# A change to a kernel

A Trainium2 kernel in raw Bass. Each change is traced through the code before it is run; then its result is given, and at the end why.

## The inputs

From the reference program:

~~~python
D_MODEL = 1024
BATCH = 1
SEQ = 256
DEPTH = 2
MLA_HEADS = 16
MLA_Q_RANK = 384
MLA_KV_RANK = 256
MLA_NOPE = 64
MLA_ROPE = 32
MLA_QK = MLA_NOPE + MLA_ROPE
MLA_V = 64
ROPE_THETA = 10000.0
Q_BLOCK = 128
GLA_HEADS = 4
GLA_DK = D_MODEL // 2 // GLA_HEADS
GLA_DV = D_MODEL // GLA_HEADS
GLA_GATE_RANK = 16
GLA_TAU = 16.0
GLA_CHUNK = 64
PEER_HEADS = 8
PEER_NKEYS = 128
PEER_EXPERTS = PEER_NKEYS * PEER_NKEYS
PEER_QDIM = 128
PEER_HALF = PEER_QDIM // 2
PEER_TOPK = 16
PEER_BLOCK = 128
NORM_EPS = 1e-6
N_MLA = (DEPTH + 1) // 2
N_GLA = DEPTH // 2
DEPTH_2 = 1
CHUNK = 64
D_CONV = 1024
CONV_WIDTH = 3
HEAD_DIM = 64
N_HEADS = 16
D_ATT = N_HEADS * HEAD_DIM
N_GROUPS = 4
EXPERTS_PER_GROUP = 8
N_EXPERTS = N_GROUPS * EXPERTS_PER_GROUP
TOP_K = 2
D_EXPERT = 512
MOE_BLOCK = 256
EPS = 1e-6
SPLITS = (D_CONV, D_CONV, D_CONV, D_ATT, D_ATT, D_ATT, N_HEADS, D_MODEL, D_MODEL)
D_IN_PROJ = sum(SPLITS)
_drawn_inputs = setup_inputs
def setup_inputs(seed=0):
    out = dict(first_inputs(seed))
    for name, value in second_inputs(seed + 1).items():
        if name != "x":
            out[name + "_2"] = value
    return out
def setup_inputs(seed=0):
    import zlib
    import numpy as np
    out = dict(_drawn_inputs(seed))
    spreads = {}
    factors = {'gla_b_g': 3.02, 'conv_b_2': 4.092, 'norm_final_g_2': 2.881}
    for name, (base, spread) in spreads.items():
        noise = np.random.default_rng([zlib.crc32(name.encode()), seed]).standard_normal(out[name].shape)
        drawn = base * np.exp(spread * noise) if base else spread * noise
        out[name] = __import__('jax').numpy.asarray(drawn.astype(out[name].dtype))
    for name, factor in factors.items():
        out[name] = (out[name] * factor).astype(out[name].dtype)
    return out
~~~

## The kernel

This version passes the check below. Parts that the changes do not touch are left out, as marked.

~~~python
import numpy as np
import concourse.bass as bass
from concourse import mybir
from contextlib import ExitStack
P = 128
S, D = 256, 1024
NT = S // P
KD = D // P
BANK = 512
EPS = 1e-6
NEG = -1e30
QR, KVR, ROPE, NOPE, DV = 384, 256, 32, 64, 64
H, QK = 16, NOPE + ROPE
HALF = ROPE // 2
GH, GDK, GDV, GR, CH = 4, 128, 256, 16, 64
TAU = 16.0
PH, PK, NKEYS = 8, 16, 128
NEXP = NKEYS * NKEYS
FH, FD = 16, 64
NG, EPG, NE, F = 4, 8, 32, 512
SLOTS = 64
ROUNDS = S // SLOTS
PAIRS = NE // 2
NW = 3
RU, RV = 8, 8
DIAGS, LEAD = 6, 2
BLK, LAG = 8, 12
AHEAD = LAG
NU = 4 * P
NB = 6
BEFORE = [("mla", 0), ("route", 0)]
BESIDE = [[("mla", 1), ("route", 1)], [("gla", 0), ("route", 2)], [("gla", 1), ("route", 3)], []]
AFTER = [("mix", 0), ("moe", 0)]
STAGES = BEFORE + [key for beside in BESIDE for key in beside] + AFTER
def attention_jobs(t):
    jobs = [f"S{t}_0", f"S{t}_1"]
    for g in range(H // 2):
        jobs.append(f"T{t}_{g}")
        if g + 2 < H // 2:
            jobs.append(f"S{t}_{g + 2}")
        jobs.append(f"O{t}_{g}")
    return jobs
def turned_jobs(t):
    return [f"oT{t}_0", f"oT{t}_1"]
def stage_jobs(stage, v):
    if stage == "mla":
        return (["x0", "x1", "down0", "down1", "cq", "ckv", "q0", "q1", "q2", "kv0", "kv1", "kv2", "kv3"]
                + [f"qT{i}" for i in range(4)] + [f"kT{i}" for i in range(4)] + attention_jobs(v) + turned_jobs(v) + ["out0", "out1"])
    if stage == "route":
        return ["x0", "x1", "q0", "q1"] + [f"s{i}" for i in range(4)]
    if stage == "gla":
        return ["x0", "x1", "q", "k", "v0", "v1", "r0", "r1", "low", "gate", "kd", "at", "kv00", "kv01", "kv10",
                "kv11", "o0", "o1", "oT0", "oT1", "out0", "out1"]
    if stage == "mix":
        return (["x00", "x01", "x10", "x11"]
                + [f"{m}{i}" for m in ("cc", "cu", "cb", "q", "k") for i in range(4)]
                + ["v00", "v01", "v10", "v11", "f"] + [f"{m}{i}" for m in ("gc", "ga") for i in range(4)]
                + attention_jobs(0) + attention_jobs(1) + turned_jobs(0) + turned_jobs(1)
                + [f"yc{i}" for i in range(4)] + [f"ya{i}" for i in range(4)] + ["o00", "o01", "o10", "o11"])
    return ["x00", "x01", "x10", "x11", "r0", "r1", "rank"]
def attention_order(t):
    return [f"m{t}_{g}" for g in range(H // 2)]
def stage_steps(kind, stage, v):
    if kind == "dve":
        if stage == "mla":
            return ["xn", "cos_arg", "lat", "qk"] + attention_order(v) + [f"n{v}", "resid"]
        if stage == "route":
            return ["xn", "shift", "ready"]
        if stage == "gla":
            return ["xn", "abs", "b", "qd", "kd", "at", "state1", "on", "state2", "resid"]
        if stage == "mix":
            return (["xn0", "xn1", "abs", "cum"] + attention_order(0) + attention_order(1)
                    + ["n0", "n1", "convy", "m", "resid"])
        return ["xn0", "xn1", "gshift", "eshift", "picked", "keys"]
    if stage == "mla":
        return ["trig"] + [f"e{v}_{g}" for g in range(H // 2)]
    if stage == "route":
        return ["exp"]
    if stage == "gla":
        return ["exp", "ln", "eb", "ekd"]
    if stage == "mix":
        return ["exp", "ln"] + [f"e{t}_{g}" for t in range(2) for g in range(H // 2)]
    return ["gexp", "eexp"]
def number(lists):
    out, n = {}, 0
    for key in STAGES:
        for name in lists(*key):
            n += 1
            out[key + (name,)] = n
    return out
JOB = number(stage_jobs)
STEP = {kind: number(lambda s, v, kind=kind: stage_steps(kind, s, v)) for kind in ("dve", "act")}
def stage_rows(stage, v):
    if stage == "mla":
        return {"x1": 2, "down0": 4, "down1": 3, "cq": 2, "q0": 1, "q1": 1, "q2": 1, "kv0": 1, "kv1": 1, "kv2": 1,
                "kv3": 10, "qT1": 1, "qT3": 1, "kT1": 1,
                **{f"{m}{v}_{g}": 1 for g in range(H // 2) for m in "TO"}, "out0": 3, "out1": 4}
    if stage == "route":
        return {"x1": 2, "q0": 3, "q1": 2, "s0": 1, "s1": 14, "s3": END[v] - sum(stage_rows(*PARTNER[v]).values()) - 22}
    return {"x1": 2, "q": 3, "k": 3, "v0": 3, "v1": 3, "r0": 3, "r1": 3, "low": 1, "gate": 8, "kd": 1, "at": 1,
            "kv01": 1, "kv11": 3, "o1": 5, "oT1": 1, "out0": 3, "out1": 4}
PARTNER = {1: ("mla", 1), 2: ("gla", 0), 3: ("gla", 1)}
READY = 12
END = {1: P - READY, 2: P - READY - LAG - 1, 3: P - READY - LAG - 1}
def row_targets():
    out, n = [0] * len(JOB), 0
    for g, beside in enumerate(BESIDE):
        n = g * P + LAG + 1 if g else 0
        for key in beside:
            more = stage_rows(*key)
            for name in stage_jobs(*key):
                n += more.get(name, 0)
                out[JOB[key + (name,)] - 1] = n
    return out
ROW_TARGET = row_targets()
class Rows:
    def __init__(self, take):
        self.take, self.n = take, 0
    def one(self):
        self.take(self.n)
        self.n += 1
    def until(self, n):
        while self.n < n:
            self.one()
    def upto(self, job):
        self.until(ROW_TARGET[job - 1])
    def part(self, job, i, n):
        at = ROW_TARGET[job - 2]
        self.until(at + (ROW_TARGET[job - 1] - at) * i // n)
    def close(self, g):
        self.until((g + 1) * P + LAG + (1 if g < 3 else 0))
def stage_pieces(stage, v):
    def two(w, names, c0=0):
        return [(w, c0, BANK, names[0]), (w, c0 + BANK, BANK, names[1])]
    if stage == "mla":
        return ([("attn_gain0", 0, D, "x1"), ("w_down", 0, BANK, "down0"), ("w_down", BANK, QR + KVR + ROPE - BANK, "down1")]
                + [("w_uq", i * BANK, BANK, f"q{i}") for i in range(3)]
                + [("w_ukv", i * BANK, BANK, f"kv{i}") for i in range(4)]
                + two("mla_w_o", ["out0", "out1"]))
    if stage == "route":
        return [(f"ffn_gain{v // 2}", 0, D, "x1")] + two(f"w_query{v // 2}", ["q0", "q1"])
    if stage == "gla":
        return ([("attn_gain1", 0, D, "x1"), ("gla_w_in", 0, BANK, "q"), ("gla_w_in", BANK, BANK, "k")]
                + two("gla_w_in", ["v0", "v1"], 2 * BANK) + two("gla_w_in", ["r0", "r1"], 4 * BANK)
                + [("gla_w_in", 6 * BANK, GR, "low")] + two("gla_w_o", ["out0", "out1"]))
    if stage == "mix":
# ... lines 147 to 154 left out
PIECES = [(key, piece) for key in STAGES for piece in stage_pieces(*key)]
def build(nc, a, out):
    f32, i32, u32 = mybir.dt.float32, mybir.dt.int32, mybir.dt.uint32
    ALU, ACT, AX = mybir.AluOpType, mybir.ActivationFunctionType, mybir.AxisListType
    X = AX.X
    ctx = ExitStack()
    with ctx:
        def sb(name, shape, dt=f32):
            return ctx.enter_context(nc.sbuf_tensor(name, shape, dt))
        def sem(name):
            return ctx.enter_context(nc.semaphore(name))
# ... lines 166 to 170 left out
        before = sb("before", [P, P])
        chunk_causal = sb("chunk_causal", [P, CH])
        iota16 = sb("iota16", [P, PK])
        iota64 = sb("iota64", [P, SLOTS])
        inv_freq = sb("inv_freq", [P, HALF])
        pos_i = sb("pos_i", [P, NT], i32)
        lat_gain = sb("lat_gain", [P, QR + KVR])
        qn_gain = sb("qn_gain", [P, QK])
# ... lines 179 to 181 left out
        w_g2 = sb("w_g2", [GR, GH * GDK])
        sub_keys = sb("sub_keys", [P, 2, NKEYS])
        conv_w = sb("conv_w", [P, 3, KD])
        conv_b = sb("conv_b", [P, KD])
# ... lines 186 to 193 left out
        px = sb("px", [P, 2, D])
        idx = sb("idx", [P, 2, P], i32)
        gate = sb("gate", [P, 2, P])
        hid = sb("hid", [P, P])
# ... lines 198 to 200 left out
        psum = ctx.enter_context(nc.psum_tensor("psum", [P, 8, BANK], f32))
        def carve(region, at, *shape):
            n = int(np.prod(shape))
            v = region[:, at:at + n]
            if len(shape) == 2:
                v = v.rearrange("p (a b) -> p a b", a=shape[0])
            if len(shape) == 3:
                v = v.rearrange("p (a b c) -> p a b c", a=shape[0], b=shape[1])
            return v
        xn = carve(work, 0, D)
        xT = carve(work, 1024, KD, P)
        m_lat, m_cT = carve(work, 2048, QR + KVR + ROPE), carve(work, 2720, 5, P)
# ... lines 213 to 221 left out
        k_V = carve(kept, 4096, NT, D)
        r_S = carve(work, 2048, 2 * PH, NKEYS)
        r_t = carve(work, 2048, PH, PK * PK)
        r_c = carve(work, 4096, PH, PK * PK)
        r_qT = carve(work, 4096, PH, P)
        r_val = carve(work, 6144, 2 * PH, PK)
        r_idx = carve(work, 6400, 2 * PH, PK)
        r_idf = carve(work, 6656, 2 * PH, PK)
        r_best = carve(work, 6912, PH, PK)
        r_pos = carve(work, 7040, PH, PK)
        r_ab = carve(work, 7168, 2, P)
        r_sel = carve(work, 7424, 2, P)
# ... lines 234 to 286 left out
        dve_step = sem("dve_step")
# ... lines 288 to 313 left out
        NCONST = 8
        SMALL_LOADS = 14
        def heads_of(g):
            return [4 * (g // 2) + g % 2, 4 * (g // 2) + g % 2 + 2]
        def job_bank(key, name):
            return psum[:, (JOB[key + (name,)] - 1) % NB, :]
        def piece_source(what, c0, n):
# ... lines 321 to 326 left out
            w = {"w_down": a["mla_w_down"], "w_uq": a["mla_w_uq"], "w_ukv": a["mla_w_ukv"], "mla_w_o": a["mla_w_o"],
                 "gla_w_in": a["gla_w_in"], "gla_w_o": a["gla_w_o"], "w_in_2": a["w_in_2"],
                 "w_conv_out": a["w_conv_out_2"], "w_att_out": a["w_att_out_2"], "w_out": a["w_out_2"],
                 "w_router": a["w_router"]}.get(what)
            if w is None:
                w = a["peer_w_query"][int(what[-1])]
            return w[:, c0:c0 + n].rearrange("(k p) n -> p k n", p=P)
        def piece_view(n):
            _, (what, c0, cols, _) = PIECES[n]
            if "gain" in what:
                return ring[:, n % NW, 0:D]
            k = {"w_uq": QR // P, "w_ukv": KVR // P}.get(what, KD)
            return ring[:, n % NW, 0:k * cols].rearrange("p (k n) -> p k n", k=k)
        def e_slot(s):
            if s < NW:
                base = ring[:, s, :]
            else:
                base = rows[:, (s - NW) * KD * BANK:(s - NW + 1) * KD * BANK]
            if s % 3 == 2:
                return base.rearrange("p (k n) -> p k n", k=F // P)
            return base.rearrange("p (k n) -> p k n", k=KD)
        @block.sync
        def _(sp):
            for t in range(NT):
                sp.dma_start(h[:, t, :], a["x"][t * P:(t + 1) * P, :]).then_inc(loaded, 16)
            for dst, src in ((pos_i[:, :], a["positions"]),
# ... lines 353 to 363 left out
                sp.dma_start(dst, src).then_inc(loaded, 16)
            for n, (key, (what, c0, cols, last)) in enumerate(PIECES):
                if n >= NW:
                    old_key, old = PIECES[n - NW]
# ... lines 368 to 371 left out
            def load_pair(r, i, n):
                for m in range(3):
                    for e in range(2):
                        s = 3 * e + m
                        if r or i:
                            if m < 2:
                                sp.wait_ge(e_gu_filled, 2 * n + m - 1)
                            else:
                                sp.wait_ge(e_y_filled, 2 * n)
                        w = (a["w_e_gate_2"], a["w_e_up_2"], a["w_e_down_2"])[m]
                        src = w[bass.ds(2 * i + e, 1), :, :].rearrange("e (k p) n -> p (e k) n", p=P)
                        sp.dma_start(e_slot(s), src).then_inc(e_w[s], 16)
            for i in range(PAIRS):
                load_pair(0, i, i)
            sp.wait_ge(dve_step, STEP["dve"][("moe", 0, "keys")])
            most = sp.value_load(e_cnt_i[0:1, 0:1], min_val=0, max_val=S)
            for r in range(1, ROUNDS):
# ... lines 389 to 392 left out
            sp.dma_start(out.rearrange("(t p) d -> p t d", p=P), e_out).then_inc(stored, 16)
            sp.wait_ge(stored, 16)
        @block.gpsimd
        def _(pool):
            pool.memset(ident[:], 0.0)
            pool.memset(causal, 0.0)
            pool.memset(ones[:], 1.0)
            pool.memset(before[:], 1.0)
            pool.memset(chunk_causal[:], 1.0)
            for j in range(HALF):
                pool.memset(inv_freq[:, j:j + 1], float(np.float32(10000.0) ** np.float32(-j / HALF)))
            pool.iota(iota16[:], [[1, PK]], base=0, channel_multiplier=0, allow_small_or_imprecise_dtypes=True)
            pool.iota(iota64[:], [[1, SLOTS]], base=0, channel_multiplier=0, allow_small_or_imprecise_dtypes=True)
            pool.memset(zeros, 0.0).then_inc(const_ready, 1)
            pool.wait_ge(const_ready, 1)
            pool.affine_select(out=ident[:], in_=ident[:], compare_op=ALU.not_equal, fill=1.0, base=0,
                               pattern=[[-1, P]], channel_multiplier=1)
            pool.affine_select(out=causal, in_=causal, compare_op=ALU.is_ge, fill=-NEG, base=0,
                               pattern=[[-1, P]], channel_multiplier=1)
            pool.affine_select(out=before[:], in_=before[:], compare_op=ALU.is_gt, fill=0.0, base=0,
                               pattern=[[1, P]], channel_multiplier=-1)
            second = rows[:, 0:CH]
            pool.affine_select(out=chunk_causal[:], in_=chunk_causal[:], compare_op=ALU.is_ge, fill=0.0, base=0,
                               pattern=[[1, CH]], channel_multiplier=-1)
            pool.affine_select(out=second, in_=ones[:, 0:CH], compare_op=ALU.is_ge, fill=0.0, base=CH,
                               pattern=[[1, CH]], channel_multiplier=-1).then_inc(const_ready, 1)
            pool.wait_ge(const_ready, 2)
            pool.affine_select(out=second, in_=second, compare_op=ALU.is_ge, fill=0.0, base=-CH,
                               pattern=[[0, CH]], channel_multiplier=1).then_inc(const_ready, 1)
            pool.wait_ge(const_ready, 3)
            pool.tensor_tensor(chunk_causal[:], chunk_causal[:], second, ALU.add).then_inc(const_ready, 1)
            def fetch_u(n):
                g, r = n // P, n % P
                if r == 0:
                    pool.wait_ge(dve_step, STEP["dve"][("route", g, "ready")])
                if n >= RU:
                    pool.wait_ge(u_used, n - RU + 1)
                pool.indirect_dma_start(out=u_rows[:, n % RU, :], out_offset=None, in_=a["peer_u"][g // 2],
                                        in_offset=bass.IndirectOffsetOnAxis(ap=idx[:, g % 2, r:r + 1], axis=0)
                                        ).then_inc(u_here[n % RU], 16)
            def fetch_v(n):
                g, r = n // P, n % P
                if n >= RV:
                    pool.wait_ge(v_used, n - RV + 1)
                pool.indirect_dma_start(out=v_rows[:, n % RV, :], out_offset=None, in_=a["peer_v"][g // 2],
                                        in_offset=bass.IndirectOffsetOnAxis(ap=idx[:, g % 2, r:r + 1], axis=0)
                                        ).then_inc(v_here[n % RV], 16)
            for n in range(NU + AHEAD):
                if n < NU:
                    fetch_u(n)
                if n >= AHEAD:
                    fetch_v(n - AHEAD)
        @block.vector
        def _(dve):
            links = [0]
            def link(ins):
                links[0] += 1
                ins.then_inc(dve_link, 1)
                dve.wait_ge(dve_link, links[0])
            def V(name, key):
                dve.sem_inc(dve_step, 1)
                done_names.append(key + (name,))
            done_names = []
            V_ = nc.vector
            last_got = [0]
            def got(key, name):
                last_got[0] = JOB[key + (name,)]
                rows_done.upto(last_got[0] - 1)
                dve.wait_ge(emptied, last_got[0])
            def act_got(key, name, job):
                rows_done.upto(JOB[key + (job,)])
                dve.wait_ge(act_step, STEP["act"][key + (name,)])
            def part(i, n):
                rows_done.part(last_got[0], i, n)
            def rstd(col, n, count):
                s = small[:, col:col + n]
                link(V_.tensor_scalar(s, s, 1.0 / count, EPS, ALU.mult, ALU.add))
                y, half = small[:, 80:80 + n], small[:, 100:100 + n]
                link(V_.tensor_scalar(half.bitcast(i32), s.bitcast(i32), 1, None, ALU.logical_shift_right))
                link(V_.tensor_scalar(y.bitcast(i32), half.bitcast(i32), -1.0, float(0x5f3759df), ALU.mult, ALU.add))
                for _ in range(4):
                    link(V_.scalar_tensor_tensor(half, y, -0.5, y, ALU.mult, ALU.mult))
                    link(V_.tensor_tensor(half, half, s, ALU.mult))
                    link(V_.scalar_tensor_tensor(y, half, 1.5, y, ALU.add, ALU.mult))
                link(V_.tensor_copy(s, y))
            def norm(src, dst, gain):
                link(V_.tensor_tensor_reduce(out=dst, in0=src, in1=src, scale=1.0, scalar=0.0, op0=ALU.mult,
                                             op1=ALU.add, accum_out=small[:, 0:1]))
                rstd(0, 1, D)
                link(V_.scalar_tensor_tensor(dst, src, small[:, 0:1], gain, ALU.mult, ALU.mult))
            piece = [0]
            def gain_piece():
                n = next(i for i in range(piece[0], len(PIECES)) if "gain" in PIECES[i][1][0])
                piece[0] = n + 1
                dve.wait_ge(weights[n % NW], 16 * (n // NW + 1))
                return piece_view(n)
            def attend(key, t, Sb, scale):
                w = (t + 1) * P
                for g in range(H // 2):
# ... lines 492 to 497 left out
                    bank = job_bank(key, f"S{t}_{g}")[:, 0:2 * w].rearrange("p (a w) -> p a w", a=2)
                    link(V_.scalar_tensor_tensor(s, bank, -scale, mask[:, 2 * P - w:].unsqueeze(1).to_broadcast([P, 2, w]),
                                                 ALU.mult, ALU.add))
                    link(V_.tensor_reduce(low, s, X, ALU.min))
                    V(f"m{t}_{g}", key)
            def divide(key, t, o):
                got(key, f"O{t}_7")
                den = small[:, 128 + H * t:128 + H * (t + 1)]
                o3 = o.rearrange("p (h d) -> p h d", h=H)
                link(V_.reciprocal(den, den))
                link(V_.tensor_tensor(o3, o3, den.unsqueeze(2).to_broadcast([P, H, DV]), ALU.mult))
                V(f"n{t}", key)
            def mla(t):
                key = ("mla", t)
                norm(h[:, t, :], xn, gain_piece())
                V("xn", key)
                tr, pf = m_trig, small[:, 16:17]
                ang, kk = tr[:, 0, :], tr[:, 1, :]
                link(V_.tensor_copy(pf, pos_i[:, t:t + 1]))
                link(V_.tensor_scalar(ang, inv_freq[:], pf, None, ALU.mult))
                link(V_.tensor_scalar(kk, ang, float(1 / (2 * np.pi)), 0.0, ALU.mult, ALU.add))
                ki = tr[:, 2, :].bitcast(i32)
                link(V_.tensor_copy(ki, kk))
                link(V_.tensor_copy(kk, ki))
                c1 = 6.28125
                c2 = float(np.float32(2 * np.pi - c1))
                c2h = float(np.round(c2 * 2 ** 21) / 2 ** 21)
                for c in (c1, c2h, float(2 * np.pi - c1 - c2h)):
                    link(V_.scalar_tensor_tensor(ang, kk, -c, ang, ALU.mult, ALU.add))
                lim = 3.1415925
                link(V_.tensor_scalar(tr[:, 3, :], ang, float(np.pi / 2), None, ALU.add))
                link(V_.tensor_scalar(kk, tr[:, 3, :], float(np.pi), float(-2 * np.pi), ALU.is_gt, ALU.mult))
                link(V_.tensor_tensor(kk, kk, tr[:, 3, :], ALU.add))
                link(V_.tensor_scalar(tr[:, 0:2, :], tr[:, 0:2, :], lim, -lim, ALU.min, ALU.max))
                V("cos_arg", key)
                got(key, "down1")
                for c, (o, n) in enumerate(((0, QR), (QR, KVR))):
                    link(V_.tensor_tensor_reduce(out=m_q.rearrange("p h d -> p (h d)")[:, 0:n], in0=m_lat[:, o:o + n], in1=m_lat[:, o:o + n],
                                                 scale=1.0, scalar=0.0, op0=ALU.mult, op1=ALU.add,
                                                 accum_out=small[:, 2 + c:3 + c]))
                    rstd(2 + c, 1, n)
                    link(V_.scalar_tensor_tensor(m_lat[:, o:o + n], m_lat[:, o:o + n], small[:, 2 + c:3 + c],
                                                 lat_gain[:, o:o + n], ALU.mult, ALU.mult))
                    part(c + 1, 3)
                V("lat", key)
                got(key, "kv3")
                link(V_.tensor_copy(m_k[:, :, NOPE:QK], m_lat[:, QR + KVR:].unsqueeze(1).to_broadcast([P, H, ROPE])))
                act_got(key, "trig", "x1")
                sin = m_trig[:, 2, :].unsqueeze(1).to_broadcast([P, H, HALF])
                cos = m_trig[:, 3, :].unsqueeze(1).to_broadcast([P, H, HALF])
                for i, (x, g) in enumerate(((m_q, qn_gain), (m_k, kn_gain))):
                    ss = small[:, 20:20 + H]
                    link(V_.tensor_tensor(m_sq, x, x, ALU.mult))
                    part(5 * i + 1, 10)
                    link(V_.tensor_reduce(ss, m_sq, X, ALU.add))
                    part(5 * i + 2, 10)
                    rstd(20, H, QK)
                    part(5 * i + 3, 10)
                    link(V_.tensor_tensor(x, x, ss.unsqueeze(2).to_broadcast([P, H, QK]), ALU.mult))
                    part(5 * i + 4, 10)
                    link(V_.tensor_tensor(x, x, g[:].unsqueeze(1).to_broadcast([P, H, QK]), ALU.mult))
                    x1, x2 = x[:, :, NOPE:NOPE + HALF], x[:, :, NOPE + HALF:QK]
                    t1, t2, t3, t4 = (m_rope[:, i] for i in range(4))
                    V_.tensor_tensor(t1, x1, cos, ALU.mult)
                    V_.tensor_tensor(t2, x2, sin, ALU.mult)
                    V_.tensor_tensor(t3, x2, cos, ALU.mult)
                    link(V_.tensor_tensor(t4, x1, sin, ALU.mult))
                    V_.tensor_tensor(x1, t1, t2, ALU.subtract)
                    link(V_.tensor_tensor(x2, t3, t4, ALU.add))
                    if i == 0:
                        part(5, 10)
                V("qk", key)
                attend(key, t, m_S, float(QK) ** -0.5)
                divide(key, t, m_o)
                got(key, "out1")
                link(V_.tensor_tensor(h[:, t, :], h[:, t, :], xn, ALU.add))
                V("resid", key)
            def top16(vals, idxs, src):
                link(V_.max(vals[:, 0:8], src))
                link(V_.max_index(idxs[:, 0:8], vals[:, 0:8], src))
                link(V_.match_replace(src, vals[:, 0:8], src, -3e38))
                link(V_.max(vals[:, 8:16], src))
                link(V_.max_index(idxs[:, 8:16], vals[:, 8:16], src))
            def route(v):
                key, b, t = ("route", v), v % 2, v % 2
                if v >= 2:
                    dve.wait_ge(experts_added, v - 1)
                norm(h[:, t, :], px[:, b, :], gain_piece())
                V("xn", key)
                ru, rp = r_idx.bitcast(u32), r_pos.bitcast(u32)
                for i in range(2 * PH):
                    if i % 8 == 0:
                        got(key, f"s{i // 4 + 1}")
                    top16(r_val[:, i, :], ru[:, i, :], r_S[:, i, :])
                    if i < 8:
                        part(i + 1, 8)
                    else:
                        part(i - 7, 22)
                link(V_.tensor_copy(r_idf, ru))
                val = r_val.rearrange("p (h c) k -> p h c k", c=2)
                c4 = r_c.rearrange("p h (a b) -> p h a b", a=PK)
                t4 = r_t.rearrange("p h (a b) -> p h a b", a=PK)
                full = [P, PH, PK, PK]
                link(V_.tensor_tensor(c4, val[:, :, 0, :].unsqueeze(3).to_broadcast(full),
                                      val[:, :, 1, :].unsqueeze(2).to_broadcast(full), ALU.add))
                for i in range(PH):
                    top16(r_best[:, i, :], rp[:, i, :], r_c[:, i, :])
                    part(i + 9, 22)
                gt = gate[:, b, :].rearrange("p (h k) -> p h k", h=PH)
                link(V_.tensor_tensor(gt, r_best, r_best[:, :, 0:1].to_broadcast([P, PH, PK]), ALU.subtract))
                V("shift", key)
                ai = r_ab.bitcast(i32)
                rpi = r_pos.bitcast(i32).rearrange("p h k -> p (h k)")
                link(V_.tensor_scalar(ai[:, 0, :], rpi, 4, None, ALU.logical_shift_right))
                link(V_.tensor_scalar(ai[:, 1, :], rpi, 15, None, ALU.bitwise_and))
                link(V_.tensor_copy(r_sel, ai))
                idf = r_idf.rearrange("p (h c) k -> p h c k", c=2)
                for c in range(2):
                    ab = r_sel[:, c, :].rearrange("p (h k) -> p h k", h=PH)
                    link(V_.tensor_tensor(t4, ab.unsqueeze(3).to_broadcast(full),
                                          iota16[:].unsqueeze(1).unsqueeze(1).to_broadcast(full), ALU.is_equal))
                    part(17 + 3 * c, 22)
                    link(V_.tensor_tensor(t4, t4, idf[:, :, c, :].unsqueeze(2).to_broadcast(full), ALU.mult))
                    part(18 + 3 * c, 22)
                    link(V_.tensor_reduce(r_ab[:, c, :].rearrange("p (h k) -> p h k", h=PH), t4, X, ALU.add))
                    part(19 + 3 * c, 22)
                link(V_.scalar_tensor_tensor(r_sel[:, 0, :], r_ab[:, 0, :], float(NKEYS), r_ab[:, 1, :], ALU.mult, ALU.add))
                link(V_.tensor_copy(idx[:, b, :], r_sel[:, 0, :]))
                act_got(key, "exp", "s3")
                den = small[:, 40:40 + PH]
                link(V_.tensor_reduce(den, gt, X, ALU.add))
                link(V_.reciprocal(den, den))
                link(V_.tensor_tensor(gt, gt, den.unsqueeze(2).to_broadcast([P, PH, PK]), ALU.mult))
                V("ready", key)
            def row(n):
                if n >= P + LAG and (n - LAG) % P == 0:
                    add_experts((n - LAG) // P - 1)
                if n < NU:
                    g, r = n // P, n % P
                    dve.wait_ge(u_here[n % RU], 16 * (n // RU + 1))
                    u = u_rows[:, n % RU, :]
                    V_.tensor_tensor_reduce(out=u, in0=u, in1=px[:, g % 2, :], scale=1.0, scalar=0.0, op0=ALU.mult,
                                            op1=ALU.add, accum_out=hid[:, r:r + 1]).then_inc(u_used, 1)
                n -= LAG - LEAD - BLK
                if n >= BLK and n % BLK == 0 and n <= NU:
                    g, r = (n - BLK) // P, (n - BLK) % P
                    c = slice(r, r + BLK)
                    dve.wait_ge(gelu_ready, n // BLK)
                    V_.tensor_tensor(wgt[:, c], gel[:, c], gate[:, g % 2, c], ALU.mult).then_inc(wgt_ready, 1)
            rows_done = Rows(row)
            def add_experts(g):
                t = g % 2
                dve.wait_ge(v_used, (g + 1) * P)
                V_.tensor_tensor(h[:, t, :], h[:, t, :], psum[:, 6:8, :].rearrange("p a b -> p (a b)"),
                                 ALU.add).then_inc(experts_added, 1)
                dve.wait_ge(experts_added, g + 1)
            def log_sigmoid_abs(z, e):
                link(V_.scalar_tensor_tensor(e, z, -1.0, z, ALU.mult, ALU.max))
            def gla(t):
                key = ("gla", t)
                if t == 0:
                    link(V_.memset(g_state, 0.0))
                norm(h[:, t, :], xn, gain_piece())
                V("xn", key)
                got(key, "gate")
                log_sigmoid_abs(g_z, g_e)
                V("abs", key)
                part(2, 8)
                dve.wait_ge(act_step, STEP["act"][key + ("ln",)])
                link(V_.scalar_tensor_tensor(g_z, g_z, 0.0, g_e, ALU.min, ALU.subtract))
                link(V_.tensor_scalar(g_z, g_z, 1.0 / TAU, None, ALU.mult))
                for hh in range(GH):
                    for c in range(2):
                        cs = slice(c * CH, (c + 1) * CH)
                        last = V_.tensor_tensor_scan(g_b[:, hh, cs], ones[:, 0:CH], g_z[:, hh, cs], 0.0, ALU.mult, ALU.add)
                link(last)
                V("b", key)
                part(5, 8)
                dve.wait_ge(act_step, STEP["act"][key + ("eb",)])
                V_.tensor_tensor(g_qT, g_qT, g_eb, ALU.mult)
                link(V_.tensor_tensor(g_enb, g_kT, g_enb, ALU.mult))
                V("qd", key)
                part(7, 8)
                dve.wait_ge(act_step, STEP["act"][key + ("ekd",)])
                link(V_.tensor_tensor(g_kd, g_kT, g_kd, ALU.mult))
                V("kd", key)
                got(key, "at")
                link(V_.scalar_tensor_tensor(g_at, g_at, 3e38, chunk_causal[:].unsqueeze(1).to_broadcast([P, GH, CH]),
                                             ALU.min, ALU.mult))
                V("at", key)
                got(key, "kv01")
                kv = [x.rearrange("p (h v) -> p h v", h=GH) for x in g_kv]
# ... lines 690 to 695 left out
                o3 = g_o.rearrange("p (h v) -> p h v", h=GH)
                sq = xn.rearrange("p (h v) -> p h v", h=GH)
                ss = small[:, 50:50 + GH]
                link(V_.tensor_tensor(sq, o3, o3, ALU.mult))
                part(1, 5)
                link(V_.tensor_reduce(ss, sq, X, ALU.add))
                part(2, 5)
                rstd(50, GH, GDV)
                part(3, 5)
                link(V_.tensor_tensor(o3, o3, ss.unsqueeze(2).to_broadcast([P, GH, GDV]), ALU.mult))
                link(V_.tensor_tensor(o3, o3, on_gain[:].unsqueeze(1).to_broadcast([P, GH, GDV]), ALU.mult))
                part(4, 5)
                link(V_.tensor_tensor(g_o, g_o, g_r, ALU.mult))
                V("on", key)
# ... lines 710 to 714 left out
                got(key, "out1")
                link(V_.tensor_tensor(h[:, t, :], h[:, t, :], xn, ALU.add))
                V("resid", key)
            def mix(v):
                key = ("mix", 0)
                gain = gain_piece()
                for t in range(NT):
                    if t:
                        got(key, "x01")
                    norm(h[:, t, :], x_xn, gain)
                    V(f"xn{t}", key)
                V_.memset(x_z[:, :, 0:2], 0.0)
                got(key, "cu3")
# ... lines 728 to 733 left out
                got(key, "f")
                link(V_.scalar_tensor_tensor(x_nf_(), x_f[0:FH], -1.0, x_f[0:FH], ALU.mult, ALU.max))
                V("abs", key)
                act_got(key, "ln", "f")
                link(V_.scalar_tensor_tensor(x_f[0:FH], x_f[0:FH], 0.0, x_nf_(), ALU.min, ALU.subtract))
                link(V_.tensor_tensor_scan(x_cum[0:FH, 0:P], ones[0:FH, :], x_f[0:FH, 0:P], 0.0, ALU.mult, ALU.add))
                link(V_.tensor_tensor_scan(x_cum[0:FH, P:S], ones[0:FH, :], x_f[0:FH, P:S], x_cum[0:FH, P - 1:P],
                                           ALU.mult, ALU.add))
                link(V_.tensor_scalar(x_ncum[0:FH], x_cum[0:FH], -1.0, None, ALU.mult))
                V("cum", key)
                attend(key, 0, x_S, 1.0)
# ... lines 745 to 757 left out
            def x_nf_():
                return x_xn[0:FH, 0:S]
# ... lines 760 to 869 left out
        def _(act):
            A_ = nc.scalar
            done_jobs, done_steps, links = [], [], [0]
            def empty(key, name, *moves):
                act.wait_ge(filled, JOB[key + (name,)])
                for dst, src, func, scale, bias in moves:
                    last = A_.activation(dst, src, func, scale=scale, bias=bias) if bias is not None else \
                        A_.activation(dst, src, func, scale=scale)
                last.then_inc(emptied, 1)
                done_jobs.append(key + (name,))
                if name != "gate":
                    rows_done.upto(JOB[key + (name,)])
            def copy(key, name, dst, cols=None, scale=1.0, func=ACT.Copy, parts=P):
                src = job_bank(key, name)
                if cols is not None:
                    src = src[:, 0:cols]
                src = src[0:parts]
                n = len(dst.shape)
                if n == 3:
                    src = src.rearrange("p (a b) -> p a b", a=dst.shape[1])
                empty(key, name, (dst, src, func, scale, None))
            def seen(key, name):
                act.wait_ge(dve_step, STEP["dve"][key + (name,)])
            def A(name, key, last):
                last.then_inc(act_step, 1)
                done_steps.append(key + (name,))
            def link(ins):
                links[0] += 1
                ins.then_inc(act_link, 1)
                act.wait_ge(act_link, links[0])
            def attend(key, t, Sb, pT, o):
                w = (t + 1) * P
                def exps(g):
                    seen(key, f"m{t}_{g}")
                    for e in range(2):
                        s = Sb[:, g % 2, e * w:(e + 1) * w]
                        den = 128 + H * t + heads_of(g)[e]
                        low = 8 + 2 * (g % 2) + e
                        last = A_.activation(s, s, ACT.Exp, scale=-1.0, bias=small[:, low:low + 1], accum_out=small[:, den:den + 1])
                        if e == 0:
                            last.then_inc(emptied, 1)
                            done_jobs.append(key + (f"S{t}_{g}",))
                    A(f"e{t}_{g}", key, last)
                    rows_done.upto(JOB[key + (f"S{t}_{g}",)])
# ... lines 914 to 921 left out
            def turn(key, t, oT):
                for i in range(2):
                    copy(key, f"oT{t}_{i}", oT[:, 4 * i:4 * i + 4, :])
            def mla(t):
                key = ("mla", t)
                for i in range(2):
# ... lines 928 to 947 left out
                for i in range(2):
                    copy(key, f"out{i}", xn[:, i * BANK:(i + 1) * BANK])
            def route(v):
                key = ("route", v)
                for i in range(2):
                    copy(key, f"x{i}", xT[:, 4 * i:4 * i + 4, :])
                for i in range(2):
                    copy(key, f"q{i}", r_qT[:, 4 * i:4 * i + 4, :])
                for i in range(4):
                    halves = r_S.rearrange("p (h c) n -> p h c n", c=2)
                    copy(key, f"s{i}", halves[:, 4 * (i // 2):4 * (i // 2) + 4, i % 2, :])
                seen(key, "shift")
                A("exp", key, A_.activation(gate[:, v % 2, :], gate[:, v % 2, :], ACT.Exp))
            def row(n):
                if n >= BLK and n % BLK == 0 and n <= NU:
                    r = (n - BLK) % P
                    c = slice(r, r + BLK)
                    act.wait_ge(u_used, n)
                    A_.activation(gel[:, c], hid[:, c], ACT.Gelu).then_inc(gelu_ready, 1)
                n -= LAG - LEAD
                if 0 <= n < NU:
                    if n % BLK == 0:
                        act.wait_ge(wgt_ready, n // BLK + 1)
                    if n >= DIAGS:
                        act.wait_ge(v_used, n - DIAGS + 1)
                    A_.activation(diag[:, n % DIAGS, :], ident[:], ACT.Copy, scale=wgt[:, n % P:n % P + 1]).then_inc(diag_ready, 1)
            rows_done = Rows(row)
            def gla(t):
                key = ("gla", t)
                for i in range(2):
# ... lines 978 to 989 left out
                A("exp", key, last)
                act.wait_ge(act_step, STEP["act"][key + ("exp",)])
                A("ln", key, A_.activation(g_e, g_e, ACT.Ln, bias=1.0))
                rows_done.part(JOB[key + ("gate",)], 2, 8)
# ... lines 994 to 1015 left out
            def mix(v):
# ... lines 1017 to 1029 left out
                A("exp", key, A_.activation(nf, nf, ACT.Exp, scale=-1.0))
                act.wait_ge(act_step, STEP["act"][key + ("exp",)])
                A("ln", key, A_.activation(nf, nf, ACT.Ln, bias=1.0))
                for m, dst in (("gc", x_gc), ("ga", x_ga)):
# ... lines 1034 to 1046 left out
            def moe(v):
# ... lines 1048 to 1062 left out
                def pair(r, i, n):
# ... lines 1064 to 1073 left out
                    for c in range(2):
                        act.wait_ge(e_y_filled, 2 * n + c + 1)
                        A_.activation(e_y[:, c * BANK:(c + 1) * BANK], psum[:, 4 + c, :], ACT.Copy).then_inc(e_y_read, 1)
                act.wait_ge(dve_step, STEP["dve"][key + ("keys",)])
                for i in range(PAIRS):
                    pair(0, i, i)
# ... lines 1080 to 1098 left out
        def _(pe):
            mm, tp = nc.tensor.matmul, nc.tensor.transpose
            done_jobs, piece = [], [0]
            def seen(key, name):
                pe.wait_ge(dve_step, STEP["dve"][key + (name,)])
            def got(key, name):
                pe.wait_ge(emptied, JOB[key + (name,)])
            def open_bank(key, name):
                n = JOB[key + (name,)]
                if n > NB:
                    pe.wait_ge(emptied, n - NB)
                return job_bank(key, name)
            def close(key, name, last):
                last.then_inc(filled, 1)
                done_jobs.append(key + (name,))
                rows_done.upto(JOB[key + (name,)])
            def next_piece():
                while "gain" in PIECES[piece[0]][1][0]:
                    piece[0] += 1
                n = piece[0]
                piece[0] += 1
                pe.wait_ge(weights[n % NW], 16 * (n // NW + 1))
                return piece_view(n)
            def transposes(key, name, sources):
                bank, at = open_bank(key, name), 0
                for s in sources:
                    parts, n = s.shape[1], s.shape[0]
                    last = tp(bank[0:parts, at:at + n], s, ident[0:n, 0:n])
                    at += n
                close(key, name, last)
            def chunks(x, i):
                return [x[:, c * P:(c + 1) * P] for c in range(4 * i, 4 * i + 4)]
            def project(key, name, lhs, rhs, kn, cols):
                bank = open_bank(key, name)
                for k in range(kn):
                    last = mm(bank[:, 0:cols], lhs(k), rhs(k), start=k == 0, stop=k == kn - 1)
                close(key, name, last)
            def project_T(key, name, w, cols, x, n):
                bank = open_bank(key, name)
                for i, c0 in enumerate(cols):
                    for k in range(KD):
                        last = mm(bank[:, i * n:(i + 1) * n], w[:, k, c0:c0 + P], x[:, k, :], start=k == 0, stop=k == KD - 1)
                close(key, name, last)
            def attend(key, t, score, Sb, pT, vals):
                w = (t + 1) * P
                def scores(g):
                    bank = open_bank(key, f"S{t}_{g}")
                    last = score(g, [bank[:, e * w:(e + 1) * w] for e in range(2)], w)
                    close(key, f"S{t}_{g}", last)
                scores(0)
                scores(1)
                for g in range(H // 2):
                    pe.wait_ge(act_step, STEP["act"][key + (f"e{t}_{g}",)])
                    transposes(key, f"T{t}_{g}", [Sb[:, g % 2, c * P:(c + 1) * P] for c in range(2 * (t + 1))])
                    if g + 2 < H // 2:
# ... lines 1154 to 1162 left out
            def turn(key, t, o):
                seen(key, f"n{t}")
                for i in range(2):
                    transposes(key, f"oT{t}_{i}", chunks(o, i))
            def mla(t):
                key = ("mla", t)
                seen(key, "xn")
# ... lines 1170 to 1192 left out
                def score(g, banks, w):
                    for e in range(2):
                        last = mm(banks[e], m_qT[0:QK, heads_of(g)[e], :], k_T[0:QK, heads_of(g)[e], 0:w], start=True, stop=True)
                    return last
# ... lines 1197 to 1199 left out
                for i in range(2):
                    w = next_piece()
                    project(key, f"out{i}", lambda k: m_oT[:, k, :], lambda k: w[:, k, :], KD, BANK)
            def route(v):
                key, b = ("route", v), v % 2
                seen(key, "xn")
# ... lines 1206 to 1218 left out
            def row(n):
                n -= LAG
                if n < 0:
                    return
                g, r = n // P, n % P
                if r == 0 and g:
                    pe.wait_ge(experts_added, g)
                pe.wait_ge(v_here[n % RV], 16 * (n // RV + 1))
                pe.wait_ge(diag_ready, n + 1)
                for c in range(2):
                    last = mm(psum[:, 6 + c, :], diag[:, n % DIAGS, :], v_rows[:, n % RV, c * BANK:(c + 1) * BANK],
                              start=r == 0, stop=r == P - 1)
                last.then_inc(v_used, 1)
            rows_done = Rows(row)
            def gla(t):
                key = ("gla", t)
                seen(key, "xn")
# ... lines 1236 to 1295 left out
                def pair_T(m, x):
                    for i in range(2):
                        w = next_piece()
                        for j in range(2):
                            project_T(key, f"{m}{2 * i + j}", w, [(2 * j + e) * P for e in range(2)], x, S)
# ... lines 1301 to 1315 left out
                    def score(g, banks, w):
                        for e, hh in enumerate(heads_of(g)):
                            half = slice(hh % 2 * FD, (hh % 2 + 1) * FD)
                            mm(banks[e], x_q[half, hh // 2, t * P:(t + 1) * P], x_k[half, hh // 2, 0:w], start=True, stop=False)
                            pick = ident[0:FH, hh:hh + 1].to_broadcast([FH, P])
                            last = mm(banks[e], pick, x_ncum[0:FH, 0:w], start=False, stop=True)
                        return last
# ... lines 1323 to 1419 left out
def kernel(**inputs):
# ... lines 1421 to 1425 left out
    def cols(v, k):
        return v.reshape(k, 128).T
# ... lines 1428 to 1447 left out
    for name, v in given.items():
        v = _np.ascontiguousarray(v)
        arrays[f"in_{name}"] = v
        a[name] = nc.dram_tensor(f"in_{name}", v.shape, _mybir.dt.from_np(v.dtype), kind="ExternalInput").ap()
    a["peer_u"], a["peer_v"] = [a["peer_u0"], a["peer_u1"]], [a["peer_v0"], a["peer_v1"]]
    out = nc.dram_tensor("out_0", (256, 1024), _mybir.dt.float32, kind="ExternalOutput").ap()
# ... lines 1454 to 1457 left out
~~~

## The check

Each version is built for the chip and then run in the instruction-level simulator with its race detector on. The run must end, and the outputs must be finite and agree with the reference within bounds. A version can fail by a data race, a semaphore race, a deadlock, NaN or inf, wrong values, a read of memory that it has not written, or a refusal by the build. The simulator fills memory that was never written with NaN and refuses most reads of bytes that still belong to an earlier tile.

## Change 1, to the kernel above

~~~diff
--- before.py
+++ after.py
@@ -65,7 +65,7 @@
         if stage == "mla":
             return ["xn", "cos_arg", "lat", "qk"] + attention_order(v) + [f"n{v}", "resid"]
         if stage == "route":
-            return ["xn", "shift", "ready"]
+            return ["xn"] + [f"ready{q}" for q in range(PH // 2)] + ["shift"]
         if stage == "gla":
             return ["xn", "abs", "b", "qd", "kd", "at", "state1", "on", "state2", "resid"]
         if stage == "mix":
@@ -96,20 +96,19 @@
                 "kv3": 10, "qT1": 1, "qT3": 1, "kT1": 1,
                 **{f"{m}{v}_{g}": 1 for g in range(H // 2) for m in "TO"}, "out0": 3, "out1": 4}
     if stage == "route":
-        return {"x1": 2, "q0": 3, "q1": 2, "s0": 1, "s1": 14, "s3": END[v] - sum(stage_rows(*PARTNER[v]).values()) - 22}
+        return {"s3": 14} if v == 0 else {"x1": 2, "q0": 3, "q1": 2, "s0": 1, "s1": 12}
     return {"x1": 2, "q": 3, "k": 3, "v0": 3, "v1": 3, "r0": 3, "r1": 3, "low": 1, "gate": 8, "kd": 1, "at": 1,
             "kv01": 1, "kv11": 3, "o1": 5, "oT1": 1, "out0": 3, "out1": 4}
-PARTNER = {1: ("mla", 1), 2: ("gla", 0), 3: ("gla", 1)}
-READY = 12
-END = {1: P - READY, 2: P - READY - LAG - 1, 3: P - READY - LAG - 1}
 def row_targets():
     out, n = [0] * len(JOB), 0
-    for g, beside in enumerate(BESIDE):
-        n = g * P + LAG + 1 if g else 0
+    for g, beside in enumerate([BEFORE] + BESIDE, -1):
+        n = max(n, g * P + LAG + 1 if g > 0 else 0)
         for key in beside:
-            more = stage_rows(*key)
+            more = stage_rows(*key) if key != ("mla", 0) else {}
             for name in stage_jobs(*key):
                 n += more.get(name, 0)
+                if name == "s3" and g >= 0:
+                    n = (g + 1) * P
                 out[JOB[key + (name,)] - 1] = n
     return out
 ROW_TARGET = row_targets()
@@ -423,8 +422,8 @@
             pool.tensor_tensor(chunk_causal[:], chunk_causal[:], second, ALU.add).then_inc(const_ready, 1)
             def fetch_u(n):
                 g, r = n // P, n % P
-                if r == 0:
-                    pool.wait_ge(dve_step, STEP["dve"][("route", g, "ready")])
+                if r % (2 * PK) == 0:
+                    pool.wait_ge(dve_step, STEP["dve"][("route", g, f"ready{r // (2 * PK)}")])
                 if n >= RU:
                     pool.wait_ge(u_used, n - RU + 1)
                 pool.indirect_dma_start(out=u_rows[:, n % RU, :], out_offset=None, in_=a["peer_u"][g // 2],
@@ -585,50 +584,52 @@
                 norm(h[:, t, :], px[:, b, :], gain_piece())
                 V("xn", key)
                 ru, rp = r_idx.bitcast(u32), r_pos.bitcast(u32)
-                for i in range(2 * PH):
-                    if i % 8 == 0:
-                        got(key, f"s{i // 4 + 1}")
-                    top16(r_val[:, i, :], ru[:, i, :], r_S[:, i, :])
-                    if i < 8:
-                        part(i + 1, 8)
-                    else:
-                        part(i - 7, 22)
-                link(V_.tensor_copy(r_idf, ru))
                 val = r_val.rearrange("p (h c) k -> p h c k", c=2)
+                idf = r_idf.rearrange("p (h c) k -> p h c k", c=2)
                 c4 = r_c.rearrange("p h (a b) -> p h a b", a=PK)
                 t4 = r_t.rearrange("p h (a b) -> p h a b", a=PK)
-                full = [P, PH, PK, PK]
-                link(V_.tensor_tensor(c4, val[:, :, 0, :].unsqueeze(3).to_broadcast(full),
-                                      val[:, :, 1, :].unsqueeze(2).to_broadcast(full), ALU.add))
-                for i in range(PH):
-                    top16(r_best[:, i, :], rp[:, i, :], r_c[:, i, :])
-                    part(i + 9, 22)
+                full = [P, 2, PK, PK]
+                for q in range(PH // 2):
+                    if q < 2:
+                        got(key, ("s1", "s3")[q])
+                    at, n = (0, 7) if q == 0 else (7 * (q - 1), 21)
+                    hs, cs = slice(2 * q, 2 * q + 2), slice(2 * q * PK, 2 * (q + 1) * PK)
+                    for i in range(4):
+                        top16(r_val[:, 4 * q + i, :], ru[:, 4 * q + i, :], r_S[:, 4 * q + i, :])
+                        if i % 2:
+                            part(at + i // 2 + 1, n)
+                    link(V_.tensor_copy(r_idf[:, 4 * q:4 * q + 4, :], ru[:, 4 * q:4 * q + 4, :]))
+                    link(V_.tensor_tensor(c4[:, hs], val[:, hs, 0, :].unsqueeze(3).to_broadcast(full),
+                                          val[:, hs, 1, :].unsqueeze(2).to_broadcast(full), ALU.add))
+                    for i in range(2):
+                        part(at + i + 3, n)
+                        top16(r_best[:, 2 * q + i, :], rp[:, 2 * q + i, :], r_c[:, 2 * q + i, :])
+                    part(at + 5, n)
+                    ai = r_ab.bitcast(i32)[:, :, cs]
+                    rpi = r_pos.bitcast(i32).rearrange("p h k -> p (h k)")[:, cs]
+                    link(V_.tensor_scalar(ai[:, 0, :], rpi, 4, None, ALU.logical_shift_right))
+                    link(V_.tensor_scalar(ai[:, 1, :], rpi, 15, None, ALU.bitwise_and))
+                    link(V_.tensor_copy(r_sel[:, :, cs], ai))
+                    for c in range(2):
+                        ab = r_sel[:, c, cs].rearrange("p (h k) -> p h k", h=2)
+                        link(V_.tensor_tensor(t4[:, hs], ab.unsqueeze(3).to_broadcast(full),
+                                              iota16[:].unsqueeze(1).unsqueeze(1).to_broadcast(full), ALU.is_equal))
+                        link(V_.tensor_tensor(t4[:, hs], t4[:, hs], idf[:, hs, c, :].unsqueeze(2).to_broadcast(full), ALU.mult))
+                        link(V_.tensor_reduce(r_ab[:, c, cs].rearrange("p (h k) -> p h k", h=2), t4[:, hs], X, ALU.add))
+                        if c == 0:
+                            part(at + 6, n)
+                    link(V_.scalar_tensor_tensor(r_sel[:, 0, cs], r_ab[:, 0, cs], float(NKEYS), r_ab[:, 1, cs], ALU.mult, ALU.add))
+                    link(V_.tensor_copy(idx[:, b, cs], r_sel[:, 0, cs]))
+                    V(f"ready{q}", key)
+                    part(at + 7, n)
                 gt = gate[:, b, :].rearrange("p (h k) -> p h k", h=PH)
                 link(V_.tensor_tensor(gt, r_best, r_best[:, :, 0:1].to_broadcast([P, PH, PK]), ALU.subtract))
                 V("shift", key)
-                ai = r_ab.bitcast(i32)
-                rpi = r_pos.bitcast(i32).rearrange("p h k -> p (h k)")
-                link(V_.tensor_scalar(ai[:, 0, :], rpi, 4, None, ALU.logical_shift_right))
-                link(V_.tensor_scalar(ai[:, 1, :], rpi, 15, None, ALU.bitwise_and))
-                link(V_.tensor_copy(r_sel, ai))
-                idf = r_idf.rearrange("p (h c) k -> p h c k", c=2)
-                for c in range(2):
-                    ab = r_sel[:, c, :].rearrange("p (h k) -> p h k", h=PH)
-                    link(V_.tensor_tensor(t4, ab.unsqueeze(3).to_broadcast(full),
-                                          iota16[:].unsqueeze(1).unsqueeze(1).to_broadcast(full), ALU.is_equal))
-                    part(17 + 3 * c, 22)
-                    link(V_.tensor_tensor(t4, t4, idf[:, :, c, :].unsqueeze(2).to_broadcast(full), ALU.mult))
-                    part(18 + 3 * c, 22)
-                    link(V_.tensor_reduce(r_ab[:, c, :].rearrange("p (h k) -> p h k", h=PH), t4, X, ALU.add))
-                    part(19 + 3 * c, 22)
-                link(V_.scalar_tensor_tensor(r_sel[:, 0, :], r_ab[:, 0, :], float(NKEYS), r_ab[:, 1, :], ALU.mult, ALU.add))
-                link(V_.tensor_copy(idx[:, b, :], r_sel[:, 0, :]))
                 act_got(key, "exp", "s3")
                 den = small[:, 40:40 + PH]
                 link(V_.tensor_reduce(den, gt, X, ALU.add))
                 link(V_.reciprocal(den, den))
                 link(V_.tensor_tensor(gt, gt, den.unsqueeze(2).to_broadcast([P, PH, PK]), ALU.mult))
-                V("ready", key)
             def row(n):
                 if n >= P + LAG and (n - LAG) % P == 0:
                     add_experts((n - LAG) // P - 1)
~~~

### Trace

1. Hunks in order.
 - `stage_steps`: route's vector steps become `xn, ready0..ready3, shift`. This touches `dve_step` numbering.
 - `stage_rows`, `row_targets`: route 0 gets 14 rows at `s3`; routes 1 to 3 end `s3` at `(g + 1) * P`. `PARTNER`, `END` and `READY` go. This touches `ROW_TARGET` for all four row runners.
 - `fetch_u`: waits `ready{r // 32}` at r = 0, 32, 64, 96 instead of one wait at r = 0. Touches `idx`.
 - `route` (vector): the work is split into four head pairs over `r_S`, `r_t`, `r_c`, `r_val`, `r_idx`, `r_ab`, `r_sel` and `idx`. The `gate` shift, exp and division now come after all four.

2. Step numbering. The order of `V` calls is xn, ready0, ready1, ready2, ready3, shift, which matches the list. ScalarE's `seen(key, "shift")` looks up the new number. No reader of the plain name `"ready"` is left in the printed lines. This closes.

3. Operand overlap inside `work`. `r_t` (2048..4096) overlays `r_S`, and `r_c` (4096..6144) overlays `r_qT` (4096..5120).
 - In pair q = 0 only `s1` has been awaited. `t4[:, 0:2]` covers 2048..2560, which is `r_S` rows 0 to 3, already consumed by `top16`. ScalarE's `s2` and `s3` copies write heads 4 to 7, rows 8 to 15, from 3072 up: disjoint.
 - `c4[:, 0:2]` covers 4096..4608, which is `r_qT` heads 0 to 3. If the matmuls follow the split of the copies (lines partly left out), `s0` and `s1` read those and `s2`, `s3` read 4608..5120. `emptied` at `s1` implies the first two are finished.
 - From q = 1, `s3` has been awaited, so all score matmuls are done. For q = 3, `t4[:, 6:8]` covers 3584..4096, rows 12 to 15, consumed in that same pair.
 The layout holds.

4. Is `idx` overwritten while GpSimd still uses it? Route 2 rewrites `idx[:, 0, :]`, and it first does `dve.wait_ge(experts_added, v - 1)`, that is 1. `add_experts(0)` waits `v_used` of 128, so every fetch of group 0 is over. Route 3 waits for 2 in the same way. Within one route, pair q writes columns 32q..32q+31 and `ready{q}` follows a linked copy, so `fetch_u(32q)` reads written indices. Closed by `experts_added` and the `link` before `V(f"ready{q}")`.

5. Row targets of route 0, by hand. `enumerate([BEFORE] + BESIDE, -1)` gives g = -1 for BEFORE, so n = 0. `("mla", 0)` adds nothing. Route 0 adds 14 at `s3`; the `g >= 0` override does not apply. Targets of `s0`, `s1` and `s2` are 0 and of `s3` is 14.
 - q = 0: `got(key, "s1")`, all parts run until 0.
 - q = 1..3: `got(key, "s3")` at q = 1, and `part(i, 21)` runs `until(14 * i // 21)`.
 - q = 1: i = 1..7, reaching 4 rows. q = 2: i = 8..14, reaching 9 rows. q = 3: at = 14, i = 15..21, reaching 14 rows.
 So VectorE runs expert rows 0 to 13 inside route 0, before `shift`.

6. What does each of those rows touch? Row n first waits `u_here`, then reduces into `hid[:, n]`. Pool has been released by `ready0`, so u rows arrive; slots reuse at n = 8 needs `u_used` 1, supplied by row 0. Then comes `n -= LAG - LEAD - BLK`, which subtracts 12 - 2 - 8 = 2, and `if n >= BLK and n % BLK == 0`. Row 10 gives n = 8: g = 0, r = 0, c = 0..8. VectorE waits `gelu_ready` 1, then issues
 `V_.tensor_tensor(wgt[:, c], gel[:, c], gate[:, g % 2, c], ALU.mult)`.
 This reads `gate[:, 0, 0:8]`.

7. Does that wait pass, or is there a hang? ScalarE's `copy(key, "s3", ...)` ends in `rows_done.upto`, running its rows 0 to 13. Its row 8 waits `u_used` 8, which VectorE's row 7 supplies, then does the Gelu and increments `gelu_ready`. Its row 10 waits `wgt_ready` 1, supplied by VectorE's row 10. TensorE's rows 12 and 13 wait `diag_ready` 1 and 2, supplied after that. GpSimd reaches `fetch_v(0)` and `fetch_v(1)` after `fetch_u(12)` and `fetch_u(13)`, whose `u_used` needs are 5 and 6. No cycle; row 10 does execute.

8. When is row 10 reached against the writing of `gate`? Row 10 needs `14 * i // 21 >= 11`, so i = 17 (14 * 17 // 21 = 11). That is `part(at + i + 3, n)` in pair q = 3 with i = 0, before `top16` of head 6. The first write of `gate[:, 0, :]` is
 `link(V_.tensor_tensor(gt, r_best, ...))`, after the whole q loop, followed by ScalarE's exp and the final multiplication by the reciprocal. `gate` is its own tensor, `sb("gate", [P, 2, P])`, and no printed line before route 0 writes it. VectorE issues in order, so row 10's read of `gate[:, 0, 0:8]` precedes every write of those bytes, on every schedule.

9. The removed protection: the old code published `V("ready", key)` after the last multiplication into `gt`, and row 0 could start only then, so `gate` was always complete. The new `ready{q}` covers `idx` alone, and no other wait takes over for `gate`.

10. Consequence if the read were let through: the unwritten bytes hold NaN, so `wgt[:, 0:8]` is NaN, ScalarE scales `ident` by it into `diag`, and TensorE accumulates it into banks 6 and 7. It would then reach `h` through `add_experts(0)`.

11. Later routes. Route 1 ends at row 128, so its rows reach at most 127; the last weight block begun there is at row 122 (n = 120) and uses `gate[:, 0]`. Group 1's first block comes at row 138, after route 1. `fetch_u(128)` waits for route 1's `ready0` and for `u_used` 121, while VectorE needs u rows up to 127. These close; the fault is confined to route 0.

12. Weighing. Overlaps, `idx` reuse and the waits hold. The certain fault is row 10 of group 0 reading `gate[:, 0, 0:8]` before anything has written it. The forecast is a failure by a read of memory never written, with NaN in the weights as its direct effect and so the nearest alternative label.

Verdict before the run: it reads memory that it has not written, or goes out of bounds (chance of passing: 4 in 100).

### Result

The version read memory that it had not written, or went out of bounds.

~~~text
RuntimeError: Attempt to read data for sbuf tensor gate (id: 33) accessed memory that's uninitialized
~~~

## Trying a fix

Steps 6 and 8 found this: the message's uninitialized `gate` (id 33) is row 10's operand `gate[:, 0, 0:8]`. The 14 in `{"s3": 14}` schedules it. A repair can keep row 10 behind route 0's final `gt` multiplication; a target of 10 does, and keeps the early `idx` release.

~~~diff
--- before.py
+++ after.py
@@ -97,5 +97,5 @@
                 **{f"{m}{v}_{g}": 1 for g in range(H // 2) for m in "TO"}, "out0": 3, "out1": 4}
     if stage == "route":
-        return {"s3": 14} if v == 0 else {"x1": 2, "q0": 3, "q1": 2, "s0": 1, "s1": 12}
+        return {"s3": 10} if v == 0 else {"x1": 2, "q0": 3, "q1": 2, "s0": 1, "s1": 12}
     return {"x1": 2, "q": 3, "k": 3, "v0": 3, "v1": 3, "r0": 3, "r1": 3, "low": 1, "gate": 8, "kd": 1, "at": 1,
             "kv01": 1, "kv11": 3, "o1": 5, "oT1": 1, "out0": 3, "out1": 4}
~~~

With a target of 10, `until(10)` ends at row 9, so VectorE issues the first `gate` read after route 0. ScalarE's rows 0 to 9 need only `u_used` 8 and make no `diag`; TensorE's do nothing. Later targets fall by at most 4 until route 1's `s3`, still 128, identically on every engine. The main risk is a second fault in left-out lines, such as the early `idx` or `r_c` use, which the first stop hid. Chance of passing: 85 in 100.

The patched version passed the check.

The run confirms that ending route 0 at row 9 removes the read of unwritten `gate` bytes, since row 10 now reads them after route 0 has written them; the patched version was not run on a chip. The patch cures the fault and gives up rows 10 to 13 inside route 0. "VectorE issues the first `gate` read after route 0" is false: route 0's `link(V_.tensor_reduce(den, gt, X, ALU.add))` reads `gate`. "identically on every engine" leaves out GpSimd, which uses no row target.

## Why change 1 failed

The rule here is that VectorE may not read bytes of a tensor before they are written; the message and the stated check give it. Before the change, the last route step `ready` held back the first u row until `gate` was complete, and route 0 had no rows at all.

A chip would be harmed: row 10 would weight eight experts by whatever `gate` held, as the code's order shows. Not run on a chip.

The trace in hindsight. The forecast was right. Steps 6 and 8 decided it and hold. Step 1 is false in one detail: it speaks of "all four row runners", but the printed code makes a `Rows` on three engines only, VectorE, ScalarE and TensorE, while GpSimd loops over `range(NU + AHEAD)` and does not read `ROW_TARGET`; the forecast does not rest on it. Step 3 rested on left-out matmul lines ("If the matmuls follow the split of the copies"); the patched version keeps that overlay and passed, which settles the doubt for the simulator alone. The same holds for step 4's `idx` reuse and step 11's later routes. Step 10's path of NaN into `h` was not run, since the simulator stopped at the read.

To carry over. When one ready signal is split so that interleaved work may start sooner, list every buffer the old signal covered, and compute from the row targets the first row that reads each one, and place it after the last write that makes the value it needs; a read after only the first write would find a half-made value.
